# A change to a kernel

A Trainium2 kernel in Tile. Each change is traced through the code before it is run; then its result is given, and at the end why.

## The inputs

From the reference program:

~~~python
D_MODEL = 1024
BATCH = 1
SEQ = 1024
DEPTH = 1
CHUNK = 64
N_MEM = 256
EPS = 1e-6
ROPE_THETA = 10000.0
NEG = -1e30
A_HEADS = 4
A_DK = 64
A_DV = 2 * A_DK
A_QK_W = A_HEADS * 2 * A_DK
A_WIDTH = A_HEADS * A_DV
Q_BLOCK = 128
B_HEADS = 8
B_DH = 64
B_WIDTH = B_HEADS * B_DH
B_LEFT_CHUNKS = 8
B_MAX_REL = 256
X_HEADS = 4
X_DH = D_MODEL // X_HEADS
D_FF = -(-(8 * D_MODEL) // (3 * 256)) * 256
OFF_QA = 0
OFF_KA = OFF_QA + A_QK_W
OFF_VA = OFF_KA + A_QK_W
OFF_QB = OFF_VA + A_WIDTH
OFF_KB = OFF_QB + B_WIDTH
OFF_VB = OFF_KB + B_WIDTH
OFF_GA = OFF_VB + B_WIDTH
OFF_GB = OFF_GA + D_MODEL
IN_COLS = OFF_GB + D_MODEL
kernel_name = "hybrid_diffattn_chunkband_memxattn_swiglu"
_drawn_inputs = setup_inputs
def setup_inputs(seed: int = 0) -> dict:
    key = jax.random.key(seed)
    ks = jax.random.split(key, 24)
    nrm = lambda k, shape, sc: jax.random.normal(k, shape, jnp.float32) * sc
    gain = lambda k, shape: 1.0 + 0.05 * jax.random.normal(k, shape, jnp.float32)
    L = DEPTH
    return {
        "x": nrm(ks[0], (BATCH, SEQ, D_MODEL), 1.0),
        "mem": nrm(ks[1], (BATCH, N_MEM, D_MODEL), 1.0),
        "norm_mix_g": gain(ks[2], (L, D_MODEL)),
        "w_in": nrm(ks[3], (L, D_MODEL, IN_COLS), D_MODEL ** -0.5),
        "lam_q1": nrm(ks[4], (L, A_DK), 0.1),
        "lam_k1": nrm(ks[5], (L, A_DK), 0.1),
        "lam_q2": nrm(ks[6], (L, A_DK), 0.1),
        "lam_k2": nrm(ks[7], (L, A_DK), 0.1),
        "subln_g": gain(ks[8], (L, A_DV)),
        "rel_bias": nrm(ks[9], (L, B_HEADS, 2 * B_MAX_REL + 1), 0.1),
        "w_up_a": nrm(ks[10], (L, A_WIDTH, D_MODEL), A_WIDTH ** -0.5),
        "w_up_b": nrm(ks[11], (L, B_WIDTH, D_MODEL), B_WIDTH ** -0.5),
        "w_out": nrm(ks[12], (L, D_MODEL, D_MODEL), D_MODEL ** -0.5),
        "norm_cross_g": gain(ks[13], (L, D_MODEL)),
        "norm_mem_g": gain(ks[14], (L, D_MODEL)),
        "w_cq": nrm(ks[15], (L, D_MODEL, D_MODEL), D_MODEL ** -0.5),
        "w_ckv": nrm(ks[16], (L, D_MODEL, 2 * D_MODEL), D_MODEL ** -0.5),
        "w_co": nrm(ks[17], (L, D_MODEL, D_MODEL), D_MODEL ** -0.5),
        "norm_ffn_g": gain(ks[18], (L, D_MODEL)),
        "w_gate_up": nrm(ks[19], (L, D_MODEL, 2 * D_FF), D_MODEL ** -0.5),
        "w_down": nrm(ks[20], (L, D_FF, D_MODEL), D_FF ** -0.5),
        "norm_final_g": gain(ks[21], (D_MODEL,)),
    }
def setup_inputs(seed=0):
    import zlib
    import numpy as np
    out = dict(_drawn_inputs(seed))
    spreads = {}
    factors = {'lam_k1': 4.019,
     'lam_q2': 4.261,
     'rel_bias': 8.0,
     'norm_cross_g': 8.0,
     'norm_mem_g': 7.287,
     'norm_ffn_g': 8.0}
    for name, (base, spread) in spreads.items():
        noise = np.random.default_rng([zlib.crc32(name.encode()), seed]).standard_normal(out[name].shape)
        drawn = base * np.exp(spread * noise) if base else spread * noise
        out[name] = __import__('jax').numpy.asarray(drawn.astype(out[name].dtype))
    for name, factor in factors.items():
        out[name] = (out[name] * factor).astype(out[name].dtype)
    return out
~~~

## The kernel

This version passes the check below. Parts that the changes do not touch are left out, as marked.

~~~python
from contextlib import ExitStack
import numpy as np
import concourse.bass as bass
import concourse.tile as tile
from concourse import mybir
from concourse.masks import make_identity
F32 = mybir.dt.float32
F32R = mybir.dt.float32r
BF16 = mybir.dt.bfloat16
AF = mybir.ActivationFunctionType
ALU = mybir.AluOpType
AX = mybir.AxisListType
P = 128
S = 1024
D = 1024
NT = S // P
KT = D // P
HALF = 512
NMEM = 256
DFF = 2816
FT = DFF // P
# ... lines 22 to 28 stand in the diff
BW = (0.5, 0.9, 1.3, 1.3)
def build(tc, x, mem, wqk, wv, wg, wup, wout, wcq, wck, wcv, wco, wgu, wdn,
          bias, lamv, subln_g, g_mix, g_cross, g_mem, g_ffn, g_final, rope, out):
    nc = tc.nc
    pe, act, dve, pool, sp = nc.tensor, nc.scalar, nc.vector, nc.gpsimd, nc.sync
# ... lines 34 to 45 stand in the diff
    pool.memset(mhalf, -0.5)
    def acc_tile():
        return psum.tile([P, HALF], F32, name="acc", tag="acc", bufs=2)
    def big_tile():
        return psum.tile([P, 2, HALF], F32, name="s", tag="s", bufs=2)
    def tr_tile():
        return psum.tile([P, HALF], F32, name="tr", tag="tr", bufs=1)
    def av_tile():
        return psum.tile([P, HALF], F32, name="av", tag="av", bufs=1)
    def t1_tile(shape):
        return t1p.tile(shape, F32R, name="t1", tag="t1")
    def split(hi, lo, src, hi_eng, lo_eng):
        if hi_eng is act:
            act.copy(out=hi, in_=src)
        elif hi_eng is dve:
            dve.tensor_copy(out=hi, in_=src)
# ... lines 62 to 72 stand in the diff
        n = len(terms)
        for i, (lh, ll, rh, rl) in enumerate(terms):
            pe.matmul(acc, lh, rh, start=(i == 0), stop=False)
            pe.matmul(acc, ll, rh, start=False, stop=False)
            pe.matmul(acc, lh, rl, start=False, stop=(i == n - 1))
    def rstd_of(ss, n):
        ms = sm.tile([P, 1], F32, name="ms")
        pool.tensor_scalar(out=ms, in0=ss, scalar1=1.0 / n, scalar2=EPS, op0=ALU.mult, op1=ALU.add)
        r = sm.tile([P, 1], F32, name="rstd")
        pool.tensor_tensor(out=r, in0=ms, in1=mhalf, op=ALU.pow)
        return r
    def rms(xt, gbc, dst):
        ss = sm.tile([P, 1], F32, name="ss")
        act.activation(dst, xt, AF.Square, accum_out=ss)
        r = rstd_of(ss, D)
        dve.scalar_tensor_tensor(out=dst, in0=xt, scalar=r, in1=gbc, op0=ALU.mult, op1=ALU.mult)
    def norm_T(xt, gbc, xn, dst_of):
        rms(xt, gbc, xn)
        to_T(xn, dst_of)
    def to_T(xn, dst_of):
        for g in range(2):
            ps = (tr_tile if g == 0 else av_tile)()
# ... lines 95 to 109 stand in the diff
            h, o = divmod(tt, 4)
            return [self.t[k // 4, h, s][:, k % 4, o * P:(o + 1) * P] for s in range(2)]
    def proj_T(acc, w, src, h):
        prod(acc, [(w[:, 0, k * P:(k + 1) * P], w[:, 1, k * P:(k + 1) * P], *src.mov(k, h)) for k in range(KT)])
# ... lines 114 to 120 stand in the diff
            self.ahead = []
        def add(self, *jobs):
            self.q.extend(jobs)
        def first(self, *jobs):
            i = 1 if self.q and self.q[0].gen is not None else 0
            self.q[i:i] = jobs
        def step(self):
            j = self.q[0]
            if j.gen is None:
# ... lines 130 to 135 left out
            except StopIteration:
                j.done = True
                self.q.pop(0)
                return 0.0
        def fill(self, us):
            while us > 0 and self.q:
                us -= self.step()
        def need(self, *jobs):
            for j in jobs:
                while not j.done:
                    self.step()
        def drain(self):
            while self.q:
                self.step()
    class Job:
        def __init__(self, ws, fn):
            self.ws, self.fn, self.gen, self.done = ws, fn, None, False
# ... lines 153 to 156 left out
    class Units:
        def __init__(self, *srcs, hi_eng=act):
            self.srcs, self.t, self.hi_eng = srcs, None, hi_eng
# ... lines 160 to 171 left out
    feed = Feed()
    stage = []
    hT = HT(t1_tile)
    with tc.tile_pool(name="at", bufs=1, reuse_waits="tile") as at:
        stage[:] = [lambda: at.tile([P, HALF], F32, name="gst", tag="gst", bufs=2)]
        def v_jobs(g, nh, dv):
            ws = Units(wv[2 * g], wv[2 * g + 1], hi_eng=pool if g == 0 else act)
            vt = []
            def run(tt):
                def go(w):
                    if tt % 2 == 0:
                        vt.append(at.tile([P, 2, HALF], F32R, name="v", tag="v", bufs=4))
# ... lines 184 to 187 left out
                    dst = vt[tt // 2][:, tt % 2].rearrange("p (h s d) -> p s h d", s=2, d=dv)
# ... lines 189 to 199 left out
        class QK:
            def __init__(self, iq, ik, is_a):
                self.k = None
                self.q = {}
                uk, uq = Units(wqk[ik]), Units(wqk[iq])
                self.jobs = [Job(u, self.go(wh, h, is_a)) for h in range(2) for wh, u in (("k", uk), ("q", uq))]
            def go(self, which, h, is_a):
                def run(w):
                    acc = acc_tile()
                    yield from projT_steps(acc, w[0], hT, h)
                    hs = slice(h * HALF, (h + 1) * HALF)
# ... lines 211 to 219 left out
                    if is_a:
                        z = at.tile([P, HALF], F32, name="r1", tag="r1", bufs=2)
                        act.activation(z, acc, AF.Copy, scale=sc)
                        for b in range(4):
                            src, dst = b * 32, (b ^ 1) * 32
# ... lines 225 to 239 left out
            def scores(self, s, c, b, k0, nk):
# ... lines 241 to 244 left out
                for j in range(nb):
                    ks = self.k[:, c, k0 + j * w:k0 + (j + 1) * w]
# ... lines 247 to 249 left out
        class UnitA:
            def __init__(self, h, b, qk, v, vj):
                self.h, self.b, self.qk, self.v = h, b, qk, v
                self.pre_s = qk.jobs[:2] if b < 4 else qk.jobs
                self.pre_t = vj[:b + 1]
                self.weight = W0 + W1 * (b + 1) / 8
# ... lines 256 to 258 left out
                p = self.p = at.tile([P, 2, S], F32, name="pp", tag="pa", bufs=2)
# ... lines 260 to 275 left out
            def tr(self, k0):
# ... lines 277 to 281 left out
                pt = self.pt = at.tile([P, 2, HALF], F32R, name="pt", tag="pt", bufs=2)
# ... lines 283 to 314 left out
        class UnitB:
            def __init__(self, pair, c, j, qk, v, vj):
                self.pair, self.c, self.j, self.qk, self.v = pair, c, j, qk, v
                self.pre_s = qk.jobs[:2] if j < 2 else qk.jobs
                self.pre_t = vj[:2 * j + 2]
                self.weight = BW[j]
            def s(self):
# ... lines 322 to 329 left out
                pp = at.tile([P, 2, 640], F32, name="pb", tag="pa", bufs=2)
# ... lines 331 to 348 left out
            def tr(self, kt):
                j, ps = self.j, self.ps
                tr = tr_tile()
                pt = at.tile([P, 2, HALF], F32R, name="pt", tag="pt", bufs=2)
# ... lines 353 to 360 left out
                lo, hi = cells[0] * P, (cells[-1] + 1) * P
# ... lines 362 to 403 left out
        gbc = at.tile([P, D], F32, name="gbc", tag="yt", bufs=1)
        for tt in range(NT):
# ... lines 406 to 416 left out
        sp.dma_start(out=lv.rearrange("p a b -> p (a b)"), in_=lamv.partition_broadcast(P))
# ... lines 418 to 426 left out
        sp.dma_start(out=g08, in_=subln_g.partition_broadcast(P))
        pool.tensor_scalar(out=g08, in0=g08, scalar1=1.0 - LAM_INIT, scalar2=0.0, op0=ALU.mult, op1=ALU.add)
        cs = at.tile([P, 2, S], F32, name="cs", tag="cs", bufs=1)
        sp.dma_start(out=cs, in_=rope.rearrange("a p t -> p a t"))
# ... lines 431 to 437 left out
        def flush():
            nonlocal pend
            if pend:
                un, g, pt = pend
# ... lines 442 to 446 left out
        def ends(age):
            while ended and step - ended[0][0] >= age:
                ended.pop(0)[1].end()
        for n, (hi, u) in enumerate(flat):
            if u is heads[hi][0] and hi < 7:
                feed.first(*qks[hi + 1].jobs)
            if n + 1 < len(flat):
                nx = flat[n + 1][1]
                feed.need(*nx.pre_s)
                nx.s()
            if u is heads[hi][0] and hi % 2 == 0 and hi > 0:
                flush()
                feed.first(*vjs[hi // 2][0])
            gs = u.groups()
            for i, g in enumerate(gs):
                us = (FA if hi < 4 else FB) * u.weight / len(gs)
                step += 1
                feed.fill(us)
                ends(2)
                pt = u.tr(g)
                flush()
                if i == 0:
                    feed.need(*u.pre_t)
                pend = (u, g, pt)
# ... lines 471 to 525 stand in the diff
                for h in range(2):
                    hs = slice(h * HALF, (h + 1) * HALF)
                    prod(pp[:, h], [(w[:, 0, k * P:(k + 1) * P], w[:, 1, k * P:(k + 1) * P], ys[k][:, 0, hs], ys[k][:, 1, hs])
                                    for k in range(4 * i, 4 * i + 4)])
                dve.tensor_tensor(out=sg[i], in0=pp.rearrange("p a b -> p (a b)"), in1=sg[i], op=ALU.mult)
# ... lines 531 to 542 stand in the diff
            cnt[0] += 1
            return alt[cnt[0] % len(alt)]()
        def out_steps(sta, ws, n, cc, tt):
            acc = out_acc()
            yield from prod_steps(acc, [(*sta(k, tt), ws[k // 2][:, 0, (k % 2) * HALF:(k % 2 + 1) * HALF],
                                         ws[k // 2][:, 1, (k % 2) * HALF:(k % 2 + 1) * HALF]) for k in range(n)], 0.65)
            xr = xrow(tt)[:, cc * HALF:(cc + 1) * HALF]
            dve.tensor_tensor(out=xr, in0=xr, in1=acc, op=ALU.add)
        def add_out(*a):
            for _ in out_steps(*a):
                pass
# ... lines 554 to 570 stand in the diff
                split(kT[0][:, c], kT[1][:, c], acc[:, :NMEM], act, dve)
            return Job(Units(wck[c]), go)
        vps = {}
        def cv_job(cc, kg):
            def go(w):
# ... lines 576 to 582 stand in the diff
                    for i in range(2):
                        k = kg * 2 + i
                        lh, ll = (mT[s][:, k, mt * P:(mt + 1) * P] for s in range(2))
                        rh, rl = (w[:, s, i * HALF:(i + 1) * HALF] for s in range(2))
                        pe.matmul(pp[:, mt], lh, rh, start=(k == 0), stop=False)
                        pe.matmul(pp[:, mt], ll, rh, start=False, stop=False)
                        pe.matmul(pp[:, mt], lh, rl, start=False, stop=(k == KT - 1))
# ... lines 590 to 597 stand in the diff
                ws = [unit(wout[cc * 4 + kh * 2 + i]) for i in range(2)]
                if kh == 1 and cc == 0:
# ... lines 600 to 606 stand in the diff
                    add_out(lambda k, t: [mg[kh * 4 + k][:, s, t * P:(t + 1) * P] for s in range(2)], ws, 4, cc, tt)
                    if kh == 1 and cc == 1:
                        xn[tt] = row_tile()
                        rms(xrow(tt), gbc, xn[tt])
                        feed.fill(2.6)
                        if tt:
                            to_T(xn[tt - 1], h2.dst(tt - 1))
        feed.add(*(cv_job(cc, kg) for cc in range(2) for kg in range(4)))
        feed.fill(5)
        to_T(xn[NT - 1], h2.dst(NT - 1))
        feed.drain()
        qs, os_ = {}, {}
# ... lines 619 to 625 stand in the diff
                act.activation(q[:, 0, dt], acc, AF.Copy, scale=0.0625)
                dve.scalar_tensor_tensor(out=q[:, 1, dt], in0=acc, scalar=0.0625, in1=q[:, 0, dt].bitcast(F32),
                                         op0=ALU.mult, op1=ALU.subtract)
            return Job(Units(wcq[h * 2 + dt]), go)
        def o_sta(h):
            return lambda k, t: [os_[h + k // 2, t // 4][:, s, k % 2, (t % 4) * P:(t % 4 + 1) * P] for s in range(2)]
        def co_job(h, cc):
            def go(w):
                for tt in range(NT):
                    yield from out_steps(o_sta(h), w, 2, cc, tt)
            return Job(Units(wco[h * 2 + cc]), go)
        class UnitX:
            def __init__(self, h, hh):
                self.h, self.hh = h, hh
            def s(self):
                h, q = self.h, qs[self.h, self.hh]
                s = big_tile()
                sq = s.rearrange("p a (b m) -> p (a b) m", m=NMEM)
                for i in range(4):
                    ts = slice(i * P, (i + 1) * P)
# ... lines 646 to 652 stand in the diff
                rs = sm.tile([P, 4], F32, name="rs4")
                dve.reciprocal(rs, sums)
                for i in range(4):
# ... lines 656 to 668 stand in the diff
                for dt in range(2):
                    av = av_tile()
                    c0 = h * 256 + dt * P
                    prod(av, [(vm[0][:, kt, c0:c0 + P], vm[1][:, kt, c0:c0 + P], pts[kt][:, 0], pts[kt][:, 1]) for kt in range(2)])
                    split(o[:, 0, dt], o[:, 1, dt], av, act, dve)
                    feed.fill(1.3)
        alt[:] = [acc_tile]
        Q = {(h, hh): [q_job(h, hh, dt) for dt in range(2)] for h in range(4) for hh in range(2)}
        W = {h: [co_job(h, cc) for cc in range(2)] for h in range(2)}
        feed.add(*Q[0, 0])
        feed.drain()
        todo = []
        hq = {}
        def norms(n):
            while len(todo) > n:
                t, xn = todo.pop(0)
                half, o = divmod(t, 4)
                for g in range(2):
                    ps = (tr_tile if g == 0 else av_tile)()
# ... lines 688 to 699 stand in the diff
                    yield from out_steps(o_sta(2), w, 4, cc, tt)
                    if cc == 1:
# ... lines 702 to 708 stand in the diff
            return Job(Units(wco[4 + cc], wco[6 + cc]), go)
        for h in range(4):
            u0, u1 = UnitX(h, 0), UnitX(h, 1)
            u0.s()
            if 0 < h < 3:
                feed.add(*W[h - 1])
            feed.add(*Q[h, 1])
            feed.fill(26 if 0 < h < 3 else 6)
            if 0 < h < 3:
                feed.need(*W[h - 1])
            u0.t()
            feed.need(*Q[h, 1])
            u1.s()
            if h < 3:
                feed.add(*Q[h + 1, 0])
                feed.fill(6)
            else:
                feed.add(last_job(0, 0))
                feed.fill(8)
# ... lines 728 to 738 stand in the diff
        ff.run()
    ctx.close()
class FeedForward:
# ... lines 742 to 819 stand in the diff
            first = n in ff.FIRST
            if first:
# ... lines 822 to 835 stand in the diff
                if n in (1, 6, 5):
                    ff.act.copy(out=r, in_=acc)
                else:
                    ff.dve.tensor_tensor(out=r, in0=r, in1=acc, op=ALU.add)
    class Tile2:
# ... lines 841 to 846 stand in the diff
            p.read(n)
            g, u, ff = self.g, self.u, self.ff
            act, dve, pool, sp = ff.act, ff.dve, ff.pool, ff.sp
            if p is g:
                if n == 1:
                    self.down_weights()
                elif n == 7:
                    act.activation(g.r[1][:, 1], g.r[1][:, 1], AF.Silu)
                elif n == 3:
                    act.activation(g.r[0], g.r[0], AF.Silu)
                elif n == 4:
# ... lines 858 to 889 stand in the diff
                q = self.items[min(k, len(self.items) - 1)][1]
# ... lines 891 to 939 stand in the diff
            make(i)
        xs = []
        sf = self.cst.tile([P, NT, 2], F32, name="sf")
        bks = {}
        fin = []
        def finish(row, o):
            for c in range(2):
                self.tc.keep_in_program_order(dve.scalar_tensor_tensor(
                    out=o[:, c], in0=xs[row][:, c], scalar=sf[:, row, 1:2], in1=gbc[:, c], op0=ALU.mult, op1=ALU.mult))
                sp.dma_start(out=self.out[row * P:(row + 1) * P, c * HALF:(c + 1) * HALF], in_=o[:, c])
        for i, (n, j) in enumerate(steps):
# ... lines 951 to 961 stand in the diff
            if first and j == 0:
                bks[b] = [self.bank() for _ in range(4)]
            hi, lo = ops.pop(i)
            for tt in range(4):
                ts = slice(tt * P, (tt + 1) * P)
                self.prod(bks[b][tt], (hi[:, 0, ts], lo[:, 0, ts]), (hi[:, 1], lo[:, 1]), first and j == 0,
                          j == FT // 2 - 1, not first)
            if j < FT // 2 - 1:
                continue
            for tt in range(4):
                half, c = {1: (0, 0), 2: (0, 0), 6: (0, 1), 5: (1, 1), 7: (1, 1), 3: (0, 1), 4: (1, 0)}[n]
# ... lines 973 to 979 stand in the diff
                    pool.tensor_tensor(out=s1, in0=s0, in1=s1, op=ALU.add)
                    pool.tensor_scalar(out=s1, in0=s1, scalar1=1.0 / D, scalar2=EPS, op0=ALU.mult, op1=ALU.add)
                    pool.tensor_tensor(out=s1, in0=s1, in1=self.mhalf, op=ALU.pow)
                    fin.append((row, o))
                    if tt:
                        finish(*fin[-2])
                    if tt == 3:
                        finish(*fin[-1])
def _cols(w, n=128):
    k, c = w.shape
    return np.ascontiguousarray(w.reshape(k // P, P, c // n, n).transpose(2, 1, 0, 3).reshape(c // n, P, -1))
def _rows(w):
    k, c = w.shape
    return np.ascontiguousarray(w.reshape(k // 256, 2, P, c // HALF, HALF).transpose(3, 0, 2, 1, 4).reshape(-1, P, D))
def _rope():
    pw = (10000.0 ** (np.arange(0, 64, 2) / 64)).astype(np.float32)
    inv = np.float32(1.0) / pw
    ang = (np.arange(S, dtype=np.float32)[:, None] * inv[None, :]).astype(np.float64)
    c, s = np.cos(ang).T.astype(np.float32), np.sin(ang).T.astype(np.float32)
    return np.ascontiguousarray(np.stack([np.concatenate([c, c, c, c]), np.concatenate([-s, s, -s, s])]))
def kernel(**inputs):
    import concourse.bacc as _bacc
    from concourse.bass_utils import run_bass_kernel_spmd as _run
    a = {k: np.asarray(v) for k, v in inputs.items()}
# ... lines 1004 to 1029 left out
    args = [nc.dram_tensor(k, v.shape, F32, kind="ExternalInput").ap() for k, v in arrays.items()]
    args.append(nc.dram_tensor("out_0_dram", (S, D), F32, kind="ExternalOutput").ap())
# ... lines 1032 to 1035 left out
~~~

## The check

Each version is built for the chip and then run in the instruction-level simulator with its race detector on. The run must end, and the outputs must be finite and agree with the reference within bounds. A version can fail by a data race, a semaphore race, a deadlock, NaN or inf, wrong values, a read of memory that it has not written, or a refusal by the build. The simulator fills memory that was never written with NaN and refuses most reads of bytes that still belong to an earlier tile. Tile gives a tile its slot at its first write; tiles of one tag take their slots in the order in which the code first writes them, while other ready work may be reordered; a deadlock over slots is found when the kernel is built. The race detector takes semaphore waits and drains, with what follows from them, as order. Queue order serves between TensorE's matmuls and transposes, except in the row-tile case below; on another engine it does not order a compute instruction's write after an earlier compute instruction's read, whatever the distance. It also counts as data races, when nothing orders them, two engines on one PSUM bank and 32-partition quadrant, reads included; two matmuls from different row tiles of one tiling mode into one bank and quadrant; and two Pool instructions in which different Q7 cores both read or both write the same 16 partitions, the cores being counted from each operand's start partition. A wait on an engine's compute instruction covers its earlier compute instructions. Most reads of SBUF or PSUM bytes last written under another tensor's name are refused, padding included.

## Change 1, to the kernel above

~~~diff
--- before.py
+++ after.py
@@ -22,7 +22,6 @@
 EPS = 1e-6
 NEG = -1e30
 LAM_INIT = 0.2
-NC = 50
 AHEAD = 4
 LAG = 1
 F0, FA, FB, W0, W1 = 3, 5.5, 3.8, 0.3, 1.2
@@ -34,12 +33,11 @@
     ctx = ExitStack()
     cst = ctx.enter_context(tc.tile_pool(name="cst", bufs=1))
     sm = ctx.enter_context(tc.tile_pool(name="sm", bufs=4))
-    dram = ctx.enter_context(tc.tile_pool(name="dr", bufs=1, space=bass.MemoryType.DRAM))
+    wp = ctx.enter_context(tc.tile_pool(name="wp", bufs=2))
+    t1p = ctx.enter_context(tc.tile_pool(name="t1", bufs=8))
     psctx = ExitStack()
     psum = psctx.enter_context(tc.tile_pool(name="ps", bufs=1, space=bass.MemoryType.PSUM))
-    early = ExitStack()
-    wp = early.enter_context(tc.tile_pool(name="wp", bufs=2))
-    t1p = early.enter_context(tc.tile_pool(name="t1", bufs=8))
+    dram = ctx.enter_context(tc.tile_pool(name="dr", bufs=1, space=bass.MemoryType.DRAM))
     ident = cst.tile([P, P], F32, name="ident")
     make_identity(nc, ident)
     mhalf = cst.tile([P, 1], F32, name="mhalf")
@@ -62,11 +60,10 @@
         else:
             pool.tensor_scalar(out=hi, in0=src, scalar1=1.0, scalar2=0.0, op0=ALU.mult, op1=ALU.add)
         lo_eng.tensor_tensor(out=lo, in0=src, in1=hi.bitcast(F32), op=ALU.subtract)
-    unit_tiles = [lambda: (wp.tile([P, D], F32, name="raw", tag="raw", bufs=2),
-                           wp.tile([P, 2, D], F32R, name="wsp", tag="wsp", bufs=3))]
     def unit(src, hi_eng=act):
-        raw, w = unit_tiles[0]()
+        raw = wp.tile([P, D], F32, name="raw", tag="raw", bufs=2)
         sp.dma_start(out=raw, in_=src)
+        w = wp.tile([P, 2, D], F32R, name="wsp", tag="wsp", bufs=3)
         split(w[:, 0], w[:, 1], raw, hi_eng, dve)
         return w
     def prod(acc, terms):
@@ -95,15 +92,15 @@
             for i in range(4):
                 k = g * 4 + i
                 pe.transpose(out=ps[:, i * P:(i + 1) * P], in_=xn[:, k * P:(k + 1) * P], identity=ident)
+            hi, lo = dst_of(g)
             v = ps.rearrange("p (a b) -> p a b", a=4)
-            for ks, hi, lo in dst_of(g):
-                split(hi, lo, v[:, ks], act, dve)
+            split(hi, lo, v, act, dve)
     class HT:
         def __init__(self, mk):
             self.t = {(g, h, s): mk([P, 4, HALF]) for h in range(2) for g in range(2) for s in range(2)}
         def dst(self, tt):
             h, o = divmod(tt, 4)
-            return lambda g: [(slice(0, 4), *(self.t[g, h, s][:, :, o * P:(o + 1) * P] for s in range(2)))]
+            return lambda g: tuple(self.t[g, h, s][:, :, o * P:(o + 1) * P] for s in range(2))
         def mov(self, k, h):
             return [self.t[k // 4, h, s][:, k % 4, :] for s in range(2)]
         def sta(self, k, tt):
@@ -114,7 +111,7 @@
     ya_d = [dram.tile([P, S], F32, name=f"ya{i}") for i in range(4)]
     yb_d = [dram.tile([P, S], F32, name=f"yb{i}") for i in range(4)]
     sg_d = [dram.tile([P, S], F32, name=f"sg{i}") for i in range(16)]
-    x_d = [dram.tile([P, D], F32, name=f"xd{i}") for i in range(NT)]
+    x_d = [dram.tile([P, 2, D], F32, name=f"xd{i}") for i in range(4)]
     class Feed:
         def __init__(self):
             self.q = []
@@ -471,55 +468,33 @@
         flush()
         feed.fill(2)
         ends(0)
-        feed.drain()
-    early.close()
     with tc.tile_pool(name="late", bufs=1, reuse_waits="tile") as lt:
-        def c_tile(shape, dt=F32, name="c"):
-            return lt.tile(shape, dt, name=name, tag="c", bufs=NC)
-        class Two:
-            def __init__(self, shape, name):
-                self.t = [c_tile(shape, F32R, name) for _ in range(2)]
-            def __getitem__(self, key):
-                return self.t[key[1]][(key[0], *key[2:])]
-        class Rows:
-            def __init__(self, n, shape, name):
-                self.per = shape[1]
-                self.t = [c_tile(shape, F32R, name) for _ in range(n // self.per)]
-            def __getitem__(self, key):
-                p, k, *rest = key
-                if isinstance(k, slice):
-                    i = k.start % self.per
-                    return self.t[k.start // self.per][(p, slice(i, i + k.stop - k.start), *rest)]
-                return self.t[k // self.per][(p, k % self.per, *rest)]
-        class HT2(HT):
-            def __init__(self):
-                self.t = {(g, h, s): Rows(4, [P, 2, HALF], "h2") for h in range(2) for g in range(2) for s in range(2)}
-            def dst(self, tt):
-                h, o = divmod(tt, 4)
-                return lambda g: [(ks, *(self.t[g, h, s][:, ks, o * P:(o + 1) * P] for s in range(2)))
-                                  for ks in (slice(0, 2), slice(2, 4))]
-        unit_tiles[0] = lambda: (c_tile([P, D], name="raw"), Two([P, D], "wsp"))
+        def t2_tile(shape):
+            return lt.tile(shape, F32R, name="t2", tag="t2", bufs=8)
+        stage[:] = [lambda: lt.tile([P, HALF], F32, name="gst", tag="xs", bufs=4)]
         def row_tile(name="xn"):
-            return c_tile([P, D], name=name)
+            return lt.tile([P, D], F32, name=name, tag="xn", bufs=3)
         def gain_tile(g):
             t = row_tile("gbc")
             sp.dma_start(out=t, in_=g.partition_broadcast(P))
             return t
         ys = []
         for src in ya_d + yb_d:
-            y = Two([P, S], "y")
+            y = t2_tile([P, 2, S])
             raw = y[:, 1].bitcast(F32)
             sp.dma_start(out=raw, in_=src)
             split(y[:, 0], y[:, 1], raw, act, dve)
             ys.append(y)
+        feed.drain()
         mg = []
         for c in range(8):
             w = unit(wup[c])
-            sg = [c_tile([P, S], name="sgt") for _ in range(2)]
+            sgt = lt.tile([P, 2, S], F32, name="sgt", tag="xs", bufs=4)
+            sg = [sgt[:, 0], sgt[:, 1]]
             for i in range(2):
                 sp.dma_start(out=sg[i], in_=sg_d[8 * i + c])
                 act.activation(sg[i], sg[i], AF.Sigmoid)
-            m = Two([P, S], "m")
+            m = t1_tile([P, 2, S])
             mg.append(m)
             for i in range(2):
                 pp = big_tile()
@@ -531,12 +506,12 @@
             pool.tensor_tensor(out=sg[0], in0=sg[0], in1=sg[1], op=ALU.add)
             split(m[:, 0], m[:, 1], sg[0], act, dve)
         xs = []
-        for tt in range(NT):
-            t = row_tile("xs")
-            sp.dma_start(out=t, in_=x[tt * P:(tt + 1) * P, :])
+        for i in range(4):
+            t = lt.tile([P, 2, D], F32, name="xs", tag="xs", bufs=4)
+            sp.dma_start(out=t, in_=x[i * 256:(i + 1) * 256, :].rearrange("(a p) d -> p a d", p=P))
             xs.append(t)
         def xrow(tt):
-            return xs[tt]
+            return xs[tt // 2][:, tt % 2]
         alt = [lambda: big_tile()[:, 0]]
         cnt = [0]
         def out_acc():
@@ -554,17 +529,16 @@
         mT, kT, vm = [], [], []
         def mem_norm():
             gm = gain_tile(g_mem)
-            mT.extend(Rows(8, [P, 4, NMEM], "mT") for _ in range(2))
+            mT.extend(t1_tile([P, 8, NMEM]) for _ in range(2))
             for mt in range(2):
                 t = row_tile("memt")
                 sp.dma_start(out=t, in_=mem[mt * P:(mt + 1) * P, :])
-                norm_T(t, gm, row_tile(), lambda g: [
-                    (slice(0, 4), *(mT[s][:, g * 4:(g + 1) * 4, mt * P:(mt + 1) * P] for s in range(2)))])
+                norm_T(t, gm, row_tile(), lambda g: tuple(mT[s][:, g * 4:(g + 1) * 4, mt * P:(mt + 1) * P] for s in range(2)))
         def ck_job(c):
             def go(w):
                 w = w[0]
                 if c == 0:
-                    kT.extend(Rows(8, [P, 4, NMEM], "kT") for _ in range(2))
+                    kT.extend(t1_tile([P, 8, NMEM]) for _ in range(2))
                 acc = acc_tile()
                 yield from prod_steps(acc[:, :NMEM], [(w[:, 0, k * P:(k + 1) * P], w[:, 1, k * P:(k + 1) * P], mT[0][:, k], mT[1][:, k])
                                                       for k in range(KT)], 0.33)
@@ -576,7 +550,7 @@
                 w = w[0]
                 if kg == 0:
                     if cc == 0:
-                        vm.extend(Rows(2, [P, 1, D], "vm") for _ in range(2))
+                        vm.extend(t1_tile([P, 2, D]) for _ in range(2))
                     vps[cc] = big_tile()
                 pp = vps[cc]
                 for mt in range(2):
@@ -590,8 +564,7 @@
                         yield 0.65
                 if kg == 3:
                     hs = slice(cc * HALF, (cc + 1) * HALF)
-                    for mt in range(2):
-                        split(vm[0][:, mt, hs], vm[1][:, mt, hs], pp[:, mt], act, dve)
+                    split(vm[0][:, :, hs], vm[1][:, :, hs], pp, act, dve)
             return Job(Units(wcv[cc * 4 + kg]), go)
         for kh in range(2):
             for cc in range(2):
@@ -600,7 +573,7 @@
                     mem_norm()
                 if kh == 1 and cc == 1:
                     gbc = gain_tile(g_cross)
-                    h2 = HT2()
+                    h2 = HT(t2_tile)
                     feed.add(*(ck_job(c) for c in range(8)))
                 xn = {}
                 for tt in range(NT):
@@ -619,7 +592,7 @@
         def q_job(h, hh, dt):
             def go(w):
                 if dt == 0:
-                    qs[h, hh] = Two([P, 2, HALF], "q")
+                    qs[h, hh] = t1_tile([P, 2, 2, HALF])
                 q = qs[h, hh]
                 acc = acc_tile()
                 yield from projT_steps(acc, w[0], h2, hh)
@@ -646,7 +619,7 @@
                     prod(sq[:, i], [(q[:, 0, dt, ts], q[:, 1, dt, ts], kT[0][:, h * 2 + dt], kT[1][:, h * 2 + dt]) for dt in range(2)])
                 mx = sm.tile([P, 4], F32, name="mx4")
                 dve.tensor_reduce(out=mx, in_=sq, axis=AX.X, op=ALU.max, negate=True)
-                p = self.p = c_tile([P, 4, NMEM], name="pc")
+                p = self.p = lt.tile([P, 4, NMEM], F32, name="pc", tag="xn", bufs=3)
                 sums = sm.tile([P, 4], F32, name="sum4")
                 for i in range(4):
                     act.activation(p[:, i], sq[:, i], AF.Exp, bias=mx[:, i:i + 1], accum_out=sums[:, i:i + 1])
@@ -656,13 +629,13 @@
                     pool.tensor_scalar(out=p[:, i], in0=p[:, i], scalar1=rs[:, i:i + 1], scalar2=0.0, op0=ALU.mult, op1=ALU.add)
             def t(self):
                 h, p = self.h, self.p
-                o = os_[h, self.hh] = Two([P, 2, HALF], "o")
+                o = os_[h, self.hh] = t1_tile([P, 2, 2, HALF])
                 pts = []
                 for kt in range(2):
                     tr = tr_tile()
                     for i in range(4):
                         pe.transpose(out=tr[:, i * P:(i + 1) * P], in_=p[:, i, kt * P:(kt + 1) * P], identity=ident)
-                    pt = c_tile([P, 2, HALF], F32R, "ptc")
+                    pt = lt.tile([P, 2, HALF], F32R, name="ptc", tag="xn", bufs=3)
                     split(pt[:, 0], pt[:, 1], tr, act, dve)
                     pts.append(pt)
                     feed.fill(1.3)
@@ -688,12 +661,10 @@
                     for i in range(4):
                         k = g * 4 + i
                         pe.transpose(out=ps[:, i * P:(i + 1) * P], in_=xn[:, k * P:(k + 1) * P], identity=ident)
-                    for i in range(2):
-                        if o == 0:
-                            hq[g * 4 + i * 2, half] = c_tile([P, 2, HALF], name="hq")
-                        (act.copy if i == 0 else dve.tensor_copy)(
-                            out=hq[g * 4 + i * 2, half][:, :, o * P:(o + 1) * P],
-                            in_=ps[:, i * 256:(i + 1) * 256].rearrange("p (a b) -> p a b", a=2))
+                    if o == 0:
+                        hq[g, half] = lt.tile([P, 4, HALF], F32, name="hq", tag="t2", bufs=8)
+                    (act.copy if g == 0 else dve.tensor_copy)(
+                        out=hq[g, half][:, :, o * P:(o + 1) * P], in_=ps.rearrange("p (a b) -> p a b", a=4))
         def last_job(hh, cc):
             def go(w):
                 for tt in range(hh * 4, hh * 4 + 4):
@@ -702,7 +673,8 @@
                         norms(1)
                         xn = row_tile()
                         rms(xrow(tt), gbc, xn)
-                        sp.dma_start(out=x_d[tt], in_=xrow(tt))
+                        if tt % 2:
+                            sp.dma_start(out=x_d[tt // 2], in_=xs[tt // 2])
                         todo.append((tt, xn))
                     else:
                         norms(0)
@@ -728,11 +700,20 @@
             u1.t()
             feed.drain()
         gbc = gain_tile(g_ffn)
-        feed.add(last_job(0, 1), last_job(1, 0))
-        feed.drain()
-        ff = FeedForward(tc, c_tile, cst, sm, dram, hq, x_d, wgu, wdn, g_final, mhalf, out)
+        jobs = [last_job(0, 1), last_job(1, 0), last_job(1, 1)]
+        feed.add(*jobs)
+        feed.need(*jobs[:2])
+        tiles = {
+            "hidden": lambda name, n: t1p.tile([P, 2, 2, HALF], F32R, name=name, tag="t1") if n in (5, 6, 7, 3) else
+            lt.tile([P, 2, 2, HALF], F32R, name=name, tag="t2", bufs=8),
+            "combo": lambda name: wp.tile([P, 2, 2, HALF], F32R, name=name, tag="wsp", bufs=3),
+            "pair": lambda name: lt.tile([P, 2, D], F32, name=name, tag="xs", bufs=4),
+            "four": lambda name: lt.tile([P, 4, HALF], F32, name=name, tag="t2", bufs=8),
+            "row": lambda name: lt.tile([P, 2, HALF], F32, name=name, tag="xn", bufs=3),
+            "sum": lambda name: wp.tile([P, 2, HALF], F32, name=name, tag="raw", bufs=2),
+        }
+        ff = FeedForward(tc, tiles, cst, dram, hq, x_d, wgu, wdn, g_final, mhalf, out)
         ff.before()
-        feed.add(last_job(1, 1))
         feed.drain()
         norms(0)
         psctx.close()
@@ -742,78 +723,74 @@
     ORDER = (1, 2, 6, 5, 7, 3, 4)
     BANK = {1: "a", 6: "a", 7: "a", 4: "a", 2: "d", 5: "c", 3: "c"}
     FIRST = (1, 2, 5)
-    def __init__(self, tc, c_tile, cst, sm, dram, hq, x_d, wgu, wdn, g_final, mhalf, out):
-        self.tc, self.c_tile, self.cst, self.sm = tc, c_tile, cst, sm
+    def __init__(self, tc, tiles, cst, dram, hq, x_d, wgu, wdn, g_final, mhalf, out):
+        self.tc, self.tiles, self.cst = tc, tiles, cst
         self.hq, self.x_d, self.wgu, self.wdn = hq, x_d, wgu, wdn
         self.g_final, self.mhalf, self.out = g_final, mhalf, out
         nc = tc.nc
         self.pe, self.act, self.dve, self.pool, self.sp = nc.tensor, nc.scalar, nc.vector, nc.gpsimd, nc.sync
-        self.a_d = [[dram.tile([P, 2, HALF], F32, name=f"ad{j}_{i}") for i in range(4)] for j in range(FT // 2)]
-        self.w_d = [[dram.tile([P, 2, HALF], F32, name=f"wd{j}_{i}") for i in range(2)] for j in range(FT // 2)]
+        self.a_d, self.s_d, self.w_d = ([dram.tile([P, 4, HALF], F32, name=f"{n}{j}") for j in range(FT // 2)]
+                                        for n in ("ad", "sd", "wd"))
         self.T = {}
-    def raw_tile(self, name="fr"):
-        return self.c_tile([P, 2, HALF], name=name)
-    def split_tile(self, name):
-        return self.c_tile([P, 2, HALF], F32R, name)
     def bank(self):
         return self.fps.tile([P, HALF], F32, name="bk", tag="bk", bufs=8)
-    def split(self, dst, src):
-        self.act.copy(out=dst[:, 0], in_=src)
-        self.dve.tensor_tensor(out=dst[:, 1], in0=src, in1=dst[:, 0].bitcast(F32), op=ALU.subtract)
+    def split(self, hi, lo, src):
+        self.act.copy(out=hi, in_=src)
+        self.dve.tensor_tensor(out=lo, in0=src, in1=hi.bitcast(F32), op=ALU.subtract)
     def prod(self, acc, l, r, start, stop, onto):
         mm = self.pe.matmul
         mm(acc, l[0], r[0], start=start, stop=False, skip_group_check=onto)
         mm(acc, l[1], r[0], start=False, stop=False, skip_group_check=onto)
         mm(acc, l[0], r[1], start=False, stop=stop, skip_group_check=onto)
     def quad(self, k, half):
-        return self.hq[k // 2 * 2, half][:, k % 2]
+        return self.hq[k // 4, half][:, k % 4:k % 4 + 2]
     def put(self, n, i, src):
-        self.T[n, i] = self.split_tile("T")
-        self.split(self.T[n, i], src)
+        t = self.T[n, i] = self.tiles["hidden"]("T", n)
+        self.split(t[:, 0], t[:, 1], src)
     def mov_early(self):
-        for i in range(4):
+        for i in (0, 2):
             self.put(1, i, self.quad(i, 0))
-        for i in range(4):
+        for i in (0, 2):
             self.put(2, i, self.quad(i + 4, 0))
     def mov_late(self):
         dve, pool, sub, quad = self.dve, self.pool, ALU.subtract, self.quad
-        for i in range(4):
+        for i in (0, 2):
             b11, b12, b22 = quad(i, 0), quad(i, 1), quad(i + 4, 1)
             dve.tensor_tensor(out=b11, in0=b12, in1=b11, op=sub)
-            pool.tensor_tensor(out=b12, in0=b22, in1=b12, op=sub)
             self.put(5, i, b11)
             dve.tensor_tensor(out=b11, in0=b22, in1=b11, op=sub)
             self.put(6, i, b11)
-        for i in range(4):
+            pool.tensor_tensor(out=b12, in0=b22, in1=b12, op=sub)
+        for i in (0, 2):
             b21 = quad(i + 4, 0)
             pool.tensor_tensor(out=b21, in0=b21, in1=quad(i, 0), op=sub)
             self.put(7, i, quad(i, 1))
-        for i in range(4):
+        for i in (0, 2):
             self.put(3, i, quad(i + 4, 1))
-        for i in range(4):
+        for i in (0, 2):
             self.put(4, i, quad(i + 4, 0))
     class Pair:
         def __init__(self, ff, f):
             self.ff, self.f = ff, f
         def load(self):
-            self.raw = [self.ff.raw_tile() for _ in range(2)]
+            self.raw = self.ff.tiles["pair"]("fr")
             for i in range(2):
-                self.ff.sp.dma_start(out=self.raw[i], in_=self.ff.wgu[self.f + i].rearrange("p (a b) -> p a b", a=2))
+                self.ff.sp.dma_start(out=self.raw[:, i], in_=self.ff.wgu[self.f + i])
             self.bk = {}
             self.w = {}
-        def make(self, n):
-            (a11, a12), (a21, a22) = ([r[:, 0], r[:, 1]] for r in self.raw)
+        def make(self, n, w, s1):
+            (a11, a12), (a21, a22) = ([self.raw[:, i, :HALF], self.raw[:, i, HALF:]] for i in range(2))
             pool, sub = self.ff.pool, ALU.subtract
             if n == 6:
-                self.s1 = self.ff.raw_tile("s1")[:, 0]
-                pool.tensor_tensor(out=self.s1, in0=a21, in1=a22, op=ALU.add)
+                self.s1 = s1
+                pool.tensor_tensor(out=s1, in0=a21, in1=a22, op=ALU.add)
                 pool.tensor_tensor(out=a21, in0=a11, in1=a21, op=sub)
-                pool.tensor_tensor(out=a11, in0=self.s1, in1=a11, op=sub)
+                pool.tensor_tensor(out=a11, in0=s1, in1=a11, op=sub)
             if n == 3:
                 pool.tensor_tensor(out=a12, in0=a12, in1=a11, op=sub)
             src = {1: a11, 2: a12, 6: a11, 7: a21, 3: a12, 4: a22}[n] if n != 5 else self.s1
-            w = self.w[n] = self.ff.split_tile("w")
-            self.ff.split(w, src)
+            self.w[n] = w
+            self.ff.split(w[:, 0], w[:, 1], src)
         def mm(self, n):
             ff = self.ff
             b = ff.BANK[n]
@@ -822,14 +799,16 @@
                 self.bk[b] = ff.bank()
             w = self.w[n]
             for i in range(4):
-                t = ff.T[n, i]
-                ff.prod(self.bk[b], [w[:, s, i * P:(i + 1) * P] for s in range(2)], [t[:, 0], t[:, 1]],
+                t = ff.T[n, i // 2 * 2]
+                ff.prod(self.bk[b], [w[:, s, i * P:(i + 1) * P] for s in range(2)], [t[:, s, i % 2] for s in range(2)],
                         first and i == 0, i == 3, not first)
         def read(self, n):
             ff = self.ff
             acc = self.bk[ff.BANK[n]]
             if n == 1:
-                self.r = [ff.raw_tile("r") for _ in range(2)]
+                self.r = [ff.tiles["sum" if self.f >= FT else "row"]("r"), None]
+            elif n == 5:
+                self.r[1] = ff.tiles["row"]("r")
             to = {1: (0, 0), 2: (0, 0), 6: (0, 1), 3: (0, 1), 5: (1, 1), 7: (1, 1)}.get(n)
             if to:
                 r = self.r[to[0]][:, to[1]]
@@ -841,6 +820,14 @@
         def __init__(self, ff, f):
             self.ff, self.f = ff, f
             self.g, self.u = ff.Pair(ff, f), ff.Pair(ff, FT + f)
+            self.w = {}
+        def make(self, p, n):
+            o = 0 if p is self.g else 1
+            if o == 0:
+                self.w[n] = self.ff.tiles["combo"]("w")
+                if n == 6:
+                    self.s1 = self.ff.tiles["sum"]("s1")
+            p.make(n, self.w[n][:, o], self.s1[:, o] if n == 6 else None)
         def items(self, ns):
             return [(self, p, n) for n in ns for p in (self.g, self.u)]
         def after(self, p, n):
@@ -858,32 +845,30 @@
                     act.activation(g.r[1][:, 0], g.bk["a"], AF.Silu)
             elif n == 3:
                 pool.tensor_tensor(out=g.r[0], in0=g.r[0], in1=u.r[0], op=ALU.mult)
-                sp.dma_start(out=ff.a_d[self.f // 2][0], in_=g.r[0])
+                sp.dma_start(out=ff.a_d[self.f // 2][:, 0:2], in_=g.r[0])
             elif n == 4:
                 pool.tensor_tensor(out=g.r[1][:, 1], in0=g.r[1][:, 1], in1=u.r[1][:, 1], op=ALU.mult)
                 dve.tensor_tensor(out=g.r[1][:, 0], in0=u.bk["a"], in1=g.r[1][:, 0], op=ALU.mult)
-                sp.dma_start(out=ff.a_d[self.f // 2][1], in_=g.r[1])
-                s12, s34 = ff.raw_tile("s12"), ff.raw_tile("s34")
+                sp.dma_start(out=ff.a_d[self.f // 2][:, 2:4], in_=g.r[1])
+                t = ff.tiles["four"]("s")
                 (a11, a21), (a12, a22) = ([r[:, 0], r[:, 1]] for r in g.r)
-                pool.tensor_tensor(out=s34[:, 0], in0=a11, in1=a21, op=ALU.subtract)
-                dve.tensor_tensor(out=s12[:, 0], in0=a21, in1=a22, op=ALU.add)
-                dve.tensor_tensor(out=s12[:, 1], in0=s12[:, 0], in1=a11, op=ALU.subtract)
-                dve.tensor_tensor(out=s34[:, 1], in0=a12, in1=s12[:, 1], op=ALU.subtract)
-                sp.dma_start(out=ff.a_d[self.f // 2][2], in_=s12)
-                sp.dma_start(out=ff.a_d[self.f // 2][3], in_=s34)
+                pool.tensor_tensor(out=t[:, 2], in0=a11, in1=a21, op=ALU.subtract)
+                dve.tensor_tensor(out=t[:, 0], in0=a21, in1=a22, op=ALU.add)
+                dve.tensor_tensor(out=t[:, 1], in0=t[:, 0], in1=a11, op=ALU.subtract)
+                dve.tensor_tensor(out=t[:, 3], in0=a12, in1=t[:, 1], op=ALU.subtract)
+                sp.dma_start(out=ff.s_d[self.f // 2], in_=t)
         def down_weights(self):
             ff, j = self.ff, self.f // 2
             pool, sp, sub = ff.pool, ff.sp, ALU.subtract
-            w = [ff.raw_tile("dw") for _ in range(2)]
+            w = ff.tiles["four"]("dw")
             for i in range(2):
-                sp.dma_start(out=w[i], in_=ff.wdn[i * (FT // 2) + j].rearrange("p (a b) -> p a b", a=2))
-            (b11, b21), (b12, b22) = ([t[:, 0], t[:, 1]] for t in w)
+                sp.dma_start(out=w[:, 2 * i:2 * i + 2], in_=ff.wdn[i * (FT // 2) + j].rearrange("p (a b) -> p a b", a=2))
+            b11, b21, b12, b22 = (w[:, i] for i in range(4))
             pool.tensor_tensor(out=b11, in0=b12, in1=b11, op=sub)
             pool.tensor_tensor(out=b12, in0=b22, in1=b12, op=sub)
             pool.tensor_tensor(out=b22, in0=b22, in1=b11, op=sub)
             pool.tensor_tensor(out=b21, in0=b21, in1=b22, op=sub)
-            for i in range(2):
-                sp.dma_start(out=ff.w_d[j][i], in_=w[i])
+            sp.dma_start(out=ff.w_d[j], in_=w)
     def make(self, i):
         if i < len(self.items):
             for k in (i, i + 4):
@@ -891,49 +876,58 @@
                 if q not in self.loaded:
                     q.load()
                     self.loaded.append(q)
-            _, p, n = self.items[i]
-            p.make(n)
+            t, p, n = self.items[i]
+            t.make(p, n)
     def before(self):
-        self.tiles = tiles = [self.Tile2(self, f) for f in range(0, FT, 2)]
+        tiles = [self.Tile2(self, f) for f in range(0, FT, 2)]
         self.items = []
         for ns, ts in ((self.ORDER[:2], tiles[:2]), (self.ORDER[2:], tiles[:2]), (self.ORDER, tiles[2:])):
             for t in ts:
                 self.items += t.items(ns)
         self.loaded = []
         self.mov_early()
-        for i in range(AHEAD):
+        for i in range(2):
             self.make(i)
     def run(self):
         with self.tc.tile_pool(name="fps", bufs=1, space=bass.MemoryType.PSUM, reuse_waits="tile") as self.fps:
+            later = []
+            for i in range(2, AHEAD):
+                self.make(i)
             for i, (t, p, n) in enumerate(self.items):
                 if i == 1:
                     self.mov_late()
                 self.make(i + AHEAD)
                 p.mm(n)
-                t.after(p, n)
+                if i < 8 and t is self.items[4][0]:
+                    later.append((t, p, n))
+                else:
+                    t.after(p, n)
+                if n == 4 and p is t.u:
+                    while later:
+                        t, p, n = later.pop(0)
+                        t.after(p, n)
             self.down()
     def operands(self, n, j):
-        a, w, n2 = self.a_d[j], self.w_d[j], FT // 2
+        a, s, w, n2 = self.a_d[j], self.s_d[j], self.w_d[j], FT // 2
         lo, hi = slice(0, HALF), slice(HALF, D)
-        return {1: (a[0][:, 0], self.wdn[j][:, lo]), 2: (a[1][:, 0], self.wdn[j][:, hi]),
-                6: (a[2][:, 1], w[1][:, 1]), 5: (a[2][:, 0], w[0][:, 0]), 7: (a[3][:, 0], w[1][:, 0]),
-                3: (a[3][:, 1], self.wdn[n2 + j][:, hi]), 4: (a[1][:, 1], w[0][:, 1])}[n]
+        return {1: (a[:, 0], self.wdn[j][:, lo]), 2: (a[:, 2], self.wdn[j][:, hi]),
+                6: (s[:, 1], w[:, 3]), 5: (s[:, 0], w[:, 0]), 7: (s[:, 2], w[:, 2]),
+                3: (s[:, 3], self.wdn[n2 + j][:, hi]), 4: (a[:, 3], w[:, 1])}[n]
     def down(self):
         act, dve, pool, sp = self.act, self.dve, self.pool, self.sp
         steps = [(n, j) for n in self.ORDER for j in range(FT // 2)]
         raws, ops = {}, {}
         def load(i):
             if i < len(steps):
-                raws[i] = self.raw_tile("dr")
+                raws[i] = self.tiles["four"]("dr")[:, 0:2]
                 for o, src in enumerate(self.operands(*steps[i])):
                     sp.dma_start(out=raws[i][:, o], in_=src)
         def make(i):
             if i < len(steps):
-                hi, lo = self.split_tile("dh"), self.split_tile("dl")
-                act.copy(out=hi, in_=raws[i])
-                dve.tensor_tensor(out=lo, in0=raws[i], in1=hi.bitcast(F32), op=ALU.subtract)
-                ops[i] = hi, lo
-        LOADS, MADE = 8, 3
+                t = self.tiles["combo"]("do")
+                self.split(t[:, 0], t[:, 1], raws[i])
+                ops[i] = t[:, 0], t[:, 1]
+        LOADS, MADE = 8, 2
         for i in range(LOADS):
             load(i)
         for i in range(MADE):
@@ -951,11 +945,11 @@
             load(i + LOADS)
             make(i + MADE)
             if i == 4:
-                for tt in range(NT):
-                    t = self.raw_tile("xr")
-                    sp.dma_start(out=t, in_=self.x_d[tt].rearrange("p (a b) -> p a b", a=2))
-                    xs.append(t)
-                gbc = self.raw_tile("gbc")
+                for x_d in self.x_d:
+                    t = self.tiles["pair"]("xr")
+                    sp.dma_start(out=t, in_=x_d)
+                    xs += [t[:, k].rearrange("p (a b) -> p a b", a=2) for k in range(2)]
+                gbc = self.tiles["row"]("gbc")
                 sp.dma_start(out=gbc, in_=self.g_final.partition_broadcast(P).rearrange("p (a b) -> p a b", a=2))
             b = "a" if self.BANK[n] == "a" else "c"
             first = n in self.FIRST
@@ -973,7 +967,7 @@
                 row = half * 4 + tt
                 dve.tensor_tensor(out=xs[row][:, c], in0=xs[row][:, c], in1=bks[b][tt], op=ALU.add)
                 if n in (3, 4):
-                    o = self.raw_tile("fin")
+                    o = self.tiles["row"]("fin")
                     for cc in range(2):
                         act.activation(o[:, cc], xs[row][:, cc], AF.Square, accum_out=sf[:, row, cc:cc + 1])
                     s0, s1 = sf[:, row, 0:1], sf[:, row, 1:2]
~~~

### Trace

1. The diff, hunk by hunk.
 - `NC` goes. `wp` and `t1p` move from `early` to `ctx`; `dram` opens after `psum`.
 - `unit` takes tags `raw` (2 slots) and `wsp` (3).
 - `to_T` and `HT.dst` handle one hi/lo pair per group. `x_d` becomes 4 tiles of [P,2,D].
 - `feed.drain()` moves into the late pool, with `stage` on tag `xs`. The shared `c` tag splits into `t1` (8), `t2` (8), `xs` (4), `xn` (3), `wsp` and `raw`.
 - mT, kT, vm, q, o and m go to `t1`; ys, h2 and hq to `t2`; pc, ptc and rows to `xn`.
 - FeedForward takes a `tiles` dict, combined g/u weights, `s_d`, a `later` list and `MADE = 2`.

2. Space. In bytes per partition: `t1` 8×8192 = 65536; `wsp` 3×8192 = 24576; `raw` 2×4096 = 8192; `t2` 65536; `xs` 32768; `xn` 12288. The sum is 208896, or 204 KiB. The Trainium skill (SBUF) gives about 208 KiB usable, so 4096 remain. `ident` takes 512, `sf` 64, `mhalf` a padded 32; the printed `sm` tags are six of 4 slots, about 768. Some `cst` and `sm` tiles stand in left-out lines, so the total cannot be closed fully, but the printed part leaves over 2.5 KiB. The early phase keeps the same pools as before.

3. Does the late `feed.drain()` touch the closed `at` pool? `stage[:]` is reassigned to `lt` before the drain, and hT lives in `t1p`, now open to the end. The gate job body is left out; the printed lines show no stale tile.

4. `t1` slots, with tiles live in code order. hT takes 8. mg takes 8 after the drain ends hT. At kh=1, cc=0, mT (2) replaces two of mg[0..3], which are finished after kh=0. kT (2) takes the other two. vm (2) comes from cv jobs, added after the loops, when mg[4..7] are finished. mT dies when cv drains. kT and vm then hold 4, leaving 4 for q and o.
 - h=0: q00, q01, o00, q10, o01; after it o00, o01 and q10 are live.
 - - h=1: q11 makes at most 4. `feed.need(*W[h - 1])` precedes `u0.t()`, so o00 and o01 are finished before o10.
 - - h=3: o20, o21, q30, q31 make at most 4; o30 takes q30's slot after `u0.s()`, and o31 takes q31's.
 The peak is 8 of 8, and each tag-order successor waits only on earlier work.

5. `xn`, 3 slots. mem_norm: gm, memt, xn = 3. The kh=1, cc=1 loop: gbc, xn[tt-1], xn[tt] = 3, since `to_T(xn[tt - 1])` precedes the next row. UnitX: pc, ptc, ptc = 3. last_job: `norms(1)` leaves one row, plus the new one, plus gbc = 3. last_job(0,0), overlapped with `u1.t()`, allocates no row because cc = 0. This closes.

6. `wsp` around the handover. `before()` runs after jobs[:2]; its make(0) and make(1) share one combo. last_job(1,1) needs two units: 3 of 3. If the feed prefetched those units earlier, they precede the combo in tag order, and the jobs owning them do not need it. No cycle forms.

7. `xs` around the handover: make(0) loads t0.g and t1.g into the slots of xs[0] and xs[1], stored by last_job(0,1) at tt = 1 and 3. make(1) loads t0.u and t1.u, which wait for xs[2] and xs[3]. Those end with the `x_d` DMAs in last_job(1,1), later in code. Does that job need anything blocked? Its units, PSUM tiles and rows do not depend on t0.u, so it proceeds.

8. `t2` in the feed-forward. hq (4), T1 (2) and T2 (2) fill 8. At i=0, `down_weights` wants a `four` slot, before mov_late in code. Can it wait for ever? hq[0,0] is last read by `in1=quad(i, 0)` in mov_late's second loop, which needs only `t1` slots (all former tenants finished) and hq data. So dw gets hq[0,0]'s slot. Next in order are T4_0 and T4_2, taking those of hq[0,1] and hq[1,1], ended by put(7) and put(3). hq[1,0] ends after put(4). Afterwards T1, T2 and T4 hold 6, leaving two for dw and s.

9. Rows, sums and banks. Each Tile2 holds g.r0, g.r1 and u.r1 (3 `xn`), plus u.r0 in `raw`. t1's items 4..7 are deferred by `later` until (t0,u,4), item 17, after t0's rows are last used. `raw`: s1 of t1 is made at i=14 with t0's u.r0 alive, 2 of 2; u.r0 of t1 arrives at 17, after make(21) last read s1. For tile 2, s1 comes at i=28 and u.r0 at 29, again 2. PSUM: a and d for four Pairs are 8 banks; t0's c waits for t0's d, read undeferred at items 2 and 3. t1's bank a is read in `later` before its n=6 accumulates on it at item 18.

10. Combos in `run`: at even i, (i,i+1), (i+2,i+3) and the new one are 3. In `down`, make(i+2) gives i, i+1, i+2 = 3. Raws: 8 loads, two made, then load(8) gives 7 of 8. Last trips stop at `i < len(steps)`. xr takes 4 `xs`; gbc and two `fin` tiles are 3 `xn`, since `finish(*fin[-2])` precedes the next.

11. Values. dw holds b11, b21, b12, b22 at 0..3; operands use w 3, 0, 2, 1 for n = 6, 5, 7, 4, as the old w[1][:,1], w[0][:,0], w[1][:,0], w[0][:,1]. s 1, 0, 2, 3 match the old s12 and s34. `T[n, i // 2 * 2]` with `i % 2` selects the same rows. In mov_late the pool write of b12 moves after both uses of b11 and reads the same values. x rows i*256 + a*128 match `tt // 2, tt % 2`.

12. New operands: the vm split reads `pp` over two banks in one instruction, which the Trainium skill (Advanced Engine Details) says TRN2 allows. Pool ops touch only SBUF tiles. Every slice of s, dw and r is written before its read, and Tile orders in-place writes against earlier readers.

13. Forecast: no fault follows from the printed lines. The riskiest new access is dw's first write at i=0 into a full `t2` tag, closed by mov_late's release of hq[0,0], which needs nothing from dw. A residue remains in the tight SBUF total and the left-out feed lines. The version should pass.

Verdict before the run: it passes the check (chance of passing: 82 in 100).

### Result

The version passed the check.

## Why change 1 passed

A near version deadlocked:

~~~text
DeadlockException: Deadlock detected!
Tile fr_10529 (needed by I-10530, InstDMACopy from kernel.py::778) is waiting for a slot of tag 'xs' of pool 'late' (bufs=4); all of that tag's slots are held by fr_10520, fr_10523, xs_7671, xs_7673.
Tile wsp_10549 (needed by I-10550, InstTensorCopy from kernel.py::57) is waiting for a slot of tag 'wsp' (without tag= or offset=, a tile's tag is its name) of pool 'wp' (bufs=3); all of that tag's slots are held by w_10526, w_10537, wsp_10544.
[cut]
~~~

From that version to this one:

~~~diff
--- before.py
+++ after.py
@@ -701,6 +701,7 @@
             feed.drain()
         gbc = gain_tile(g_ffn)
-        feed.add(last_job(0, 1), last_job(1, 0))
-        feed.drain()
+        jobs = [last_job(0, 1), last_job(1, 0), last_job(1, 1)]
+        feed.add(*jobs)
+        feed.need(*jobs[:2])
         tiles = {
             "hidden": lambda name, n: t1p.tile([P, 2, 2, HALF], F32R, name=name, tag="t1") if n in (5, 6, 7, 3) else
@@ -714,5 +715,4 @@
         ff = FeedForward(tc, tiles, cst, dram, hq, x_d, wgu, wdn, g_final, mhalf, out)
         ff.before()
-        feed.add(last_job(1, 1))
         feed.drain()
         norms(0)
@@ -887,9 +887,11 @@
         self.loaded = []
         self.mov_early()
-        for i in range(AHEAD):
+        for i in range(2):
             self.make(i)
     def run(self):
         with self.tc.tile_pool(name="fps", bufs=1, space=bass.MemoryType.PSUM, reuse_waits="tile") as self.fps:
             later = []
+            for i in range(2, AHEAD):
+                self.make(i)
             for i, (t, p, n) in enumerate(self.items):
                 if i == 1:
~~~

The version holds at the handover into the feed-forward. `before()` now runs `for i in range(2):`, so `make(0)` and `make(1)` fill only one `wsp` combo. `w` takes its other half from t0.u, whose `fr` tile waits for an `xs` slot that `xs[2]` or `xs[3]` still holds. Those two end only with the `x_d` stores in `last_job(1, 1)`, which needs two `wsp` units. With `bufs=3`, one waiting combo leaves exactly two slots.

The near version ran `for i in range(AHEAD):` with `AHEAD = 4`, so a second combo was made before that job. Its message shows the result: `wsp_10549` waits while `w_10526`, `w_10537` and `wsp_10544` hold the tag, and `fr_10529` waits while `fr_10520`, `fr_10523`, `xs_7671` and `xs_7673` hold `xs`. The combos need the load, the load needs the job, and the job needs its second unit.

Now `self.make(i)` for 2 and 3 stands at the head of `run()`, after `feed.drain()`. The job is also queued before `before()`; no run shows how far that alone helps, and the prefetch lines are left out. The slot rule comes from Tile and the message, and the build stopped before any program existed.

On a chip. No chip run of this version is shown, and a pass in the simulator leaves that open.

The trace in hindsight. Steps 6 and 7 decided it: one combo plus two units is 3 of 3, and `last_job(1, 1)` needs nothing that waits for t0.u. Step 13 ranked dw's first write as riskiest, while the near version deadlocked over `xs` and `wsp`, the tags of steps 6 and 7. The pass settles the space doubt of step 2 (208896 bytes printed, 4096 left under 208 KiB) for this build, and the deadlock doubts. Step 3 rested on the left-out gate body, and step 6 covered the left-out prefetch by an if.

To carry over. When weights for a next phase are made ahead of the last job of the old one, count the slots that job still needs in each shared tag, and check whether the early tiles wait on tiles that only the job releases.
